# A change to a kernel

A Trainium2 kernel in raw Bass. Each change is traced through the code before it is run; then its result is given, and at the end why.

## The inputs

From the reference program:

~~~python
D_MODEL = 1024
BATCH = 1
SEQ = 256
DEPTH = 1
D_MIX = D_MODEL
D_CONV = D_MIX // 2
CONV_GROUPS = 8
CONV_GROUP_DIM = D_CONV // CONV_GROUPS
CONV_WIDTH = 3
GDN_HEADS = 4
GDN_HEAD_DIM = (D_MIX - D_CONV) // GDN_HEADS
GDN_WIDTH = GDN_HEADS * GDN_HEAD_DIM
GDN_CONV_WIDTH = 4
GDN_CHUNK = 64
D_FF = 2816
NORM_EPS = 1e-6
D_IN_PROJ = 3 * D_CONV + 4 * GDN_WIDTH + 2 * GDN_HEADS
CONV_DIM = 1024
CONV_KERNEL = 31
N_HEADS = 8
QK_NOPE_DIM = 128
QK_ROPE_DIM = 64
V_HEAD_DIM = 128
Q_LORA_RANK = 384
KV_LORA_RANK = 256
ROPE_THETA = 10000.0
Q_BLOCK = 128
D_FF_2 = 4 * D_MODEL
N_BRANCHES = 2
EPS = 1e-6
IN_WIDTHS = (2 * CONV_DIM, Q_LORA_RANK, KV_LORA_RANK, QK_ROPE_DIM, N_BRANCHES * D_MODEL)
IN_DIM = sum(IN_WIDTHS)
IN_SPLIT = tuple(int(v) for v in np.cumsum(IN_WIDTHS)[:-1])
_drawn_inputs = setup_inputs
def setup_inputs(seed=0):
    out = dict(first_inputs(seed))
    for name, value in second_inputs(seed + 1).items():
        if name != "x":
            out[name + "_2"] = value
    return out
def setup_inputs(seed=0):
    import zlib
    import numpy as np
    out = dict(_drawn_inputs(seed))
    spreads = {}
    factors = {'gdn_A_log': 3.783,
     'gdn_dt_bias': 8.0,
     'gdn_out_norm': 3.848,
     'ffn2_norm': 3.378,
     'b_ada_2': 3.886,
     'g_pre_mix_2': 7.503,
     'g_post_mix_2': 8.0,
     'g_pre_mlp_2': 8.0,
     'g_post_mlp_2': 8.0,
     'conv_b_2': 52.902,
     'conv_norm_g_2': 7.974,
     'conv_norm_b_2': 64.0,
     'q_norm_g_2': 8.0,
     'kv_norm_g_2': 8.0}
    for name, (base, spread) in spreads.items():
        noise = np.random.default_rng([zlib.crc32(name.encode()), seed]).standard_normal(out[name].shape)
        drawn = base * np.exp(spread * noise) if base else spread * noise
        out[name] = __import__('jax').numpy.asarray(drawn.astype(out[name].dtype))
    for name, factor in factors.items():
        out[name] = (out[name] * factor).astype(out[name].dtype)
    return out
~~~

## The kernel

This version passes the check below. Parts that the changes do not touch are left out, as marked.

~~~python
from contextlib import ExitStack
import numpy as np
import concourse.bass as bass
from concourse import mybir
F32 = mybir.dt.float32
F32R = mybir.dt.float32r
BF16 = mybir.dt.bfloat16
I32 = mybir.dt.int32
ACT = mybir.ActivationFunctionType
ALU = mybir.AluOpType
AX_X = mybir.AxisListType.X
P = 128
T = 256
D = 1024
KT = D // P
EPS = 1e-6
# ... lines 17 to 21 left out
CH = 128
# ... lines 23 to 29 left out
ROPE = 64
# ... lines 31 to 38 left out
ATT_SCALE = float((NOPE + ROPE) ** -0.5)
SLOTS = 3
SLAB = 2048
ADA_TILES = 6 * KT
ADA_STEPS = ADA_TILES // 2
# ... lines 44 to 50 stand in the diff
    _at += _width
N_CONST = _at
N_CONST_FIRST = C["swap"]
N_CONST_BOTH = C["upper"]
VECS = {}
_rows = [0, 0, 0, 0, 0]
for _g, _name, _n in ((4, "ffn1_norm", 8), (0, "mix_norm", 8), (0, "conv_out_norm", 4), (0, "gdn_out_norm", 1),
                      (0, "ffn2_norm", 8), (0, "final_norm", 8), (0, "conv_short_w", 12), (0, "gdn_conv_w", 48),
                      (1, "g_pre_mix_2", 8), (1, "g_post_mix_2", 8), (1, "g_pre_mlp_2", 8), (1, "g_post_mlp_2", 8),
                      (1, "conv_b_2", 8), (1, "conv_norm_g_2", 8), (1, "conv_norm_b_2", 8), (1, "q_norm_g_2", 3),
                      (1, "kv_norm_g_2", 2), (1, "c_2", 8), (1, "b_ada_2", 48)):
    VECS[_name] = (_g, _rows[_g])
    _rows[_g] += _n
_rows[2] = _rows[3] = 124
STAGE_ROWS = tuple(_rows)
def constants():
    t = np.zeros((P, N_CONST), np.float32)
    p = np.arange(P)
    def put(name, a):
        t[:a.shape[0], C[name]:C[name] + a.shape[1]] = a
    put("ident", np.eye(P))
    put("ones", np.ones((P, P)))
    swap = np.zeros((P, P))
# ... lines 74 to 98 left out
    put("grp_row_of", grp.reshape(P, 32))
    put("grp_sel", sel.reshape(8, 512))
    rs = np.zeros((8, 8, P))
    for r in range(8):
        rs[r, r, :] = 1
    put("row_sel", rs.reshape(8, 1024))
    restart = np.ones((8, T))
    restart[:, ::CH] = 0
    put("restart", restart)
# ... lines 108 to 113 stand in the diff
    return t
def slab_plan():
    plan = []
# ... lines 117 to 136 left out
SEQUENCES = {
    "x_high": (("n1_xh", 8), ("n2_xh", 8), ("mo_xh", 4), ("n3_xh", 8), ("h_xh", 8), ("c_xh", 8), ("h2_xh", 8)),
    "x_low": (("n1_xl", 8), ("n2_xl", 8), ("mo_xl", 4), ("n3_xl", 8), ("h_xl", 8), ("c_xl", 8), ("h2_xl", 8)),
    "y_high": (("lat_yh", 5), ("o_yh", 8), ("w_yh", 4)),
    "y_low": (("lat_yl", 5), ("o_yl", 8), ("w_yl", 4)),
    "squares": (("n1_sq", 4), ("n2_sq", 4), ("n3_sq", 4), ("f_sq", 4)),
# ... lines 143 to 153 stand in the diff
    "hidden_silu": (("ffn1_silu", FF_STEPS), ("ffn2_silu", FF_STEPS)),
    "hidden": (("ffn1_h", FF_STEPS), ("ffn2_h", FF_STEPS), ("mlp_sq", MLP_STEPS)),
    "hidden_high": (("ffn1_fh", FF_STEPS), ("ffn2_fh", FF_STEPS), ("mlp_fh", MLP_STEPS)),
# ... lines 157 to 191 left out
        self.engine, self.semaphore, self.n = engine, semaphore, 0
# ... lines 193 to 195 left out
    def sync(self):
        self.engine.wait_ge(self.semaphore, self.n)
# ... lines 198 to 204 left out
def two_blocks(nc, a):
    with ExitStack() as ctx:
# ... lines 207 to 214 left out
        resid = sb("resid", [P, KT, T])
        xh = sb("xh", [P, KT, T], F32R)
        xl = sb("xl", [P, KT, T], F32R)
        vec = sb("vec", [P, 4 * P + STAGE_ROWS[4]])
        ada_raw = sb("ada_raw", [P, KT, 256])
        ada_sum = sb("ada_sum", [P, 256])
        ada = sb("ada", [P, ADA_TILES])
        mods = sb("mods", [P, 4, KT])
        c_act = sb("c_act", [P, KT])
        rstd = sb("rstd", [P, T])
        std = sb("std", [P, T])
# ... lines 226 to 228 left out
        hid = sb("hid", [P, 4, 2 * T])
# ... lines 230 to 232 left out
        att_col = sb("att_col", [P, 16])
# ... lines 234 to 238 left out
        def tiles(ap, n):
            return ap.rearrange("p (n t) -> p n t", n=n)
        pt_mem = ada_raw[:, :, :].rearrange("p k m -> p (k m)")
        tap_mem = tiles(pt_mem[:, 6 * P:6 * P + 2 * T], 2)
        ps = [ctx.enter_context(nc.psum_tensor(f"ps{i}", [P, 512], F32)) for i in range(8)]
# ... lines 244 to 250 stand in the diff
        def tap(k, t):
            r = k * KT + t
            return vec[:, (2 + r // 124) * P + r % 124:(2 + r // 124) * P + r % 124 + 1]
        def pair(ap):
            return ap.rearrange("p (m t) -> p m t", m=2)
        def spread(ap, n):
            return ap.unsqueeze(1).to_broadcast([ap.shape[0], n, ap.shape[1]])
# ... lines 258 to 298 left out
        qn = tiles(w_qn, KT)
        w_kn = w2(2048)
        kn = tiles(w_kn, KT)
        w_qr = w2(2048)
        qr_raw = tiles(w_qr[:, 0:1024], 4)
        qr = tiles(w_qr[:, 1024:2048], 4)
        w_v = w2(2048)
        v = tiles(w_v, 2)
        kr_raw = w2(T)
        kr = w2(T)
        cosines = w2(T)
        sines = w2(T)
        stage = tiles(lt_mat[:, 0:5 * P], 5)
        lat = tiles(w_v[:, 0:5 * T], 5)
# ... lines 313 to 318 stand in the diff
        prob_t = [pt_mem[:, n * 3 * P:(n + 1) * 3 * P] for n in range(2)]
        gate_mem = {"gate_b": tiles(con[:, N_CONST_BOTH:N_CONST_BOTH + KT * T], KT), "gate_a": qn}
        assert used["w1"] <= 17600 and used["w2"] <= 13560, used
        named = {}
        def S(name):
            name = SHARED.get(name, (name, 0))[0]
            if name not in named:
                named[name] = sem("s_" + name)
            return named[name]
        def at(name, count):
            return S(name), count + SHARED.get(name, (name, 0))[1]
        slot_loaded = [sem(f"slot{i}_loaded") for i in range(SLOTS)]
        high_done = sem("high_done")
        low_done = sem("low_done")
# ... lines 333 to 343 left out
        def _(sp):
# ... lines 345 to 350 left out
            def wide(s, slot_of, w, c0):
                free(s)
                sp.dma_start(slot(slot_of, KT), rows[w][:, :, bass.ds(c0, 256)]).then_inc(slot_loaded[slot_of % SLOTS], 16)
# ... lines 354 to 442 left out
        def _(pool):
# ... lines 444 to 447 left out
            def modulation(step):
# ... lines 449 to 453 left out
                pool.tensor_tensor(flat[:, 0:1024], flat[:, 0:1024], flat[:, 1024:2048], ALU.add).then_inc(S("ada_part"), 1)
                pool.wait_ge(*at("ada_part", step * 3 + 2))
                pool.tensor_tensor(flat[:, 0:512], flat[:, 0:512], flat[:, 512:1024], ALU.add).then_inc(S("ada_part"), 1)
                pool.wait_ge(*at("ada_part", step * 3 + 3))
                if not isinstance(step, int) or step:
                    pool.wait_ge(*at("ada_taken", step))
                pool.tensor_tensor(ada_sum[:, :], flat[:, 0:256], flat[:, 256:512], ALU.add).then_inc(S("ada_free"), 1)
            def squares(n, ready, dst):
                for b in range(4):
                    pool.wait_ge(*at(ready, b + 1))
                    pool.tensor_tensor(dst[:, 2 * b:2 * b + 2, :], resid[:, 2 * b:2 * b + 2, :], resid[:, 2 * b:2 * b + 2, :],
                                       ALU.mult).then_inc(S(n + "_sq"), 1)
# ... lines 466 to 477 left out
            for k in range(3):
                for t in range(4):
                    dst = cc if k == 0 else g_row
                    ins = pool.tensor_scalar(dst[:, t, :], mpad[:, t, k:k + T], col("conv_short_w", 4 * k + t), 0.0, ALU.mult,
                                             ALU.add)
                ps_(ins)
                ps_.sync()
                if k:
                    ps_(pool.tensor_tensor(cc[:, :, :], cc[:, :, :], g_row[:, :, :], ALU.add))
                    ps_.sync()
            pool.tensor_tensor(cc[:, :, :], cc[:, :, :], cb[:, :, :], ALU.mult).then_inc(S("short_y"), 1)
            pool.wait_ge(*at("short_y", 1))
            pool.tensor_tensor(sq[:, 4:8, :], cc[:, :, :], cc[:, :, :], ALU.mult).then_inc(S("short_sq"), 1)
# ... lines 491 to 498 stand in the diff
            magic = 12582912.0
            lim = 3.1415925
            ang, turns, part = tap_mem[:, 0, :], tap_mem[:, 1, :], w_v[:, 0:T]
            def step(ins):
                ps_(ins)
                ps_.sync()
            pool.wait_ge(*at("pos_loaded", 16))
            pool.wait_ge(*at("ada_taken", ADA_STEPS))
            step(pool.tensor_copy(ang, cosines.bitcast(I32)))
            step(pool.tensor_scalar(ang, ang, const("inv_freq", 1), 0.0, ALU.mult, ALU.add))
            for dst, quarter, shift in ((sines, 0.0, 0.0), (cosines, 0.25, float(np.float32(np.pi / 2)))):
# ... lines 510 to 518 left out
                ins = pool.tensor_scalar(dst, dst, -lim, 0.0, ALU.max, ALU.add)
                if quarter:
                    ins.then_inc(S("angles"), 1)
# ... lines 522 to 524 left out
            for group in POOL_TILES:
                pool.wait_ge(*at("glu", group[-1] // 2 + 1))
                sums = conv[:, group[0]:group[-1] + 1, :]
                for k in range(TAPS):
                    for n, t in enumerate(group):
                        if k == 0:
                            ins = pool.tensor_scalar(conv[:, t, :], upad[:, t, 0:T], tap(0, t), col("conv_b_2", t), ALU.mult,
                                                     ALU.add)
                        else:
                            ins = pool.tensor_scalar(tap_mem[:, n, :], upad[:, t, k:k + T], tap(k, t), 0.0, ALU.mult, ALU.add)
                    ps_(ins)
                    ps_.sync()
                    if k:
                        ins = pool.tensor_tensor(sums, sums, tap_mem[:, :, :], ALU.add)
# ... lines 539 to 549 left out
        def _(act):
# ... lines 551 to 561 left out
            def norm_in(n, ready, gain):
                for t in range(KT):
                    if t % 2 == 0:
                        act.wait_ge(*at(ready, t // 2 + 1))
                    act.activation(xh[:, t, :], resid[:, t, :], ACT.Copy, scale=col(gain, t)).then_inc(S(n + "_xh"), 1)
            def high_pair(n, ready, gain, b, high):
                act.wait_ge(*at(ready, b + 1))
                for t in (2 * b, 2 * b + 1):
                    act.activation(high[:, t, :], resid[:, t, :], ACT.Copy, scale=col(gain, t)).then_inc(S(n + "_xh"), 1)
            def square_pair(n, b):
                act.activation(sq[:, 2 * b:2 * b + 2, :], resid[:, 2 * b:2 * b + 2, :], ACT.Square).then_inc(S(n + "_sq"), 1)
            def root(n, src, dst, width):
                act.wait_ge(*at(n + "_stat", 1))
                act.activation(dst, src, ACT.Sqrt, scale=1.0 / width, bias=eps[0:dst.shape[0], :]).then_inc(S(n + "_std"), 1)
            def ffn(name):
                s0 = FIRST[name + "_gate"]
                def silu(count):
                    act.wait_ge(*at(name + "_gate", count))
                    act.activation(hid[:, 1, :], hid[:, 0, :], ACT.Silu).then_inc(S(name + "_silu"), 1)
                def round_hidden(count):
                    act.wait_ge(*at(name + "_h", count))
                    act.activation(fh[:, :, :], pair(hid[:, 3, :]), ACT.Copy).then_inc(S(name + "_fh"), 1)
                cast(s0 + 3)
                silu(1)
                if name == "ffn1":
                    g, r = VECS["c_2"]
                    act.wait_ge(*at("vec", 2))
                    act.activation(c_act[:, :], vec[:, g * P + r:g * P + r + KT], ACT.Silu).then_inc(S("c_act"), 1)
                cast(s0 + 4)
                round_hidden(1)
                with act.Fori(0, FF_STEPS - 1) as i:
                    s = s0 + 2
                    cast_in_loop(s + 3, i, 3, 1)
                    silu(i + 2)
                    cast_in_loop(s + 4, i, 3, 1)
                    act.wait_ge(taken, i * 3 + (s + 3))
# ... lines 598 to 604 stand in the diff
                src = a[name]
                if name == "conv_short_w" or name == "gdn_conv_w":
                    src = src[0].rearrange("k (t p) -> (k t) p", p=P)
                elif name == "final_norm":
# ... lines 609 to 622 left out
            act.wait_ge(*at("vec", 1))
# ... lines 624 to 635 left out
            def silu_qkv(n):
                act.wait_ge(*at("conv4_done", 2 * (n + 1)))
                act.activation(qkv[:, 2 * n:2 * n + 2, :], qkv[:, 2 * n:2 * n + 2, :], ACT.Silu).then_inc(S("qkv_silu"), 1)
                if n < 4:
# ... lines 640 to 642 left out
                    act.activation(sq[:, 2 * n:2 * n + 2, :], qkv[:, 2 * n:2 * n + 2, :], ACT.Square).then_inc(S("qk_sq"), 1)
# ... lines 644 to 670 left out
            for u in range(UNITS):
                act.activation(v_beta[:, u * P:(u + 1) * P], ps[2 + u // 4][:, (u % 4) * P:(u % 4 + 1) * P], ACT.Copy,
                               scale=cols[:, 8 + u:9 + u]).then_inc(S("v_nat"), 1)
# ... lines 674 to 677 left out
            for u in range(UNITS):
                dst = k_dec[:, u * P:(u + 1) * P] if u < 4 else k_be[:, (u - 4) * P:(u - 3) * P]
                scale = cols[:, 20 + u:21 + u] if u < 4 else cols[:, 28 + u - 4:29 + u - 4]
# ... lines 681 to 692 left out
            act.activation(o_t[:, :, 0:CH], tiles(ps[3][:, :], 4), ACT.Copy).then_inc(S("o_t"), 1)
            cast(s0 + 13 + 3)
            act.wait_ge(*at("o_mm", 2))
            act.activation(o_t[:, :, CH:2 * CH], tiles(ps[2][:, :], 4), ACT.Copy).then_inc(S("o_t"), 1)
            act.wait_ge(*at("o_t", 2))
            act.activation(sq[:, 0:4, :], o_t[:, :, :], ACT.Square).then_inc(S("o_sq"), 1)
            root("o", ps[3][0:8, 0:T], small[0:8, 6, :], DH)
            for n in range(2):
                act.wait_ge(*at("short_out", n + 1))
                act.wait_ge(taken, FIRST["mix_out"])
                act.activation(xh[:, 2 * n:2 * n + 2, :], cb[:, 2 * n:2 * n + 2, :], ACT.Copy).then_inc(S("mo_xh"), 1)
# ... lines 704 to 707 left out
            for n in range(2):
                act.wait_ge(*at("gdn_out", n + 1))
                act.activation(xh[:, 4 + 2 * n:6 + 2 * n, :], o_t[:, 2 * n:2 * n + 2, :], ACT.Copy).then_inc(S("mo_xh"), 1)
# ... lines 711 to 716 left out
            cast(FIRST["mix_out"] + 3 + 3)
            root("n3", ps[6][:, 0:T], std[:, :], D)
# ... lines 719 to 731 stand in the diff
                act.wait_ge(taken, s + 2)
                if n:
                    act.wait_ge(*at("glu", n))
                act.activation(hid[:, 0, :], ps[5 + 2 * (n % 2)][:, :], ACT.Sigmoid).then_inc(S("glu_sig"), 1)
# ... lines 736 to 740 left out
            for n in range(3):
                cast(s + n + 3)
                act.wait_ge(taken, s + n + 1)
                bank = ps[4 + n % 2]
                if n < 2:
                    act.activation(lat[:, 2 * n:2 * n + 2, :], pair(bank[:, :]), ACT.Copy).then_inc(S("lat"), 1)
                else:
                    act.activation(lat[:, 4, :], bank[:, 0:T], ACT.Copy).then_inc(S("lat"), 1)
                    act.activation(kr_raw, bank[:, T:2 * T], ACT.Copy).then_inc(S("lat"), 1)
            act.wait_ge(*at("lat", 4))
            act.activation(lat_sq, lat[:, :, :], ACT.Square).then_inc(S("lat_sq"), 1)
            def gate_logits(phase, n, bank):
# ... lines 753 to 755 left out
                act.activation(gate_mem[phase][:, 2 * n:2 * n + 2, :], pair(bank[:, :]), ACT.Copy).then_inc(S("logits"), 1)
            gate_logits("gate_b", 0, ps[5])
            act.wait_ge(*at("lat_stat", 1))
            act.activation(hid[:, 0, 0:T], ps[6][:, 0:T], ACT.Sqrt, scale=1.0 / Q_LAT, bias=eps).then_inc(S("lat_std"), 1)
            act.activation(hid[:, 0, T:2 * T], ps[6][:, T:2 * T], ACT.Sqrt, scale=1.0 / KV_LAT, bias=eps).then_inc(S("lat_std"), 1)
            for t in range(5):
                act.wait_ge(*at("lat_n", 1))
                gain = col("q_norm_g_2", t) if t < 3 else col("kv_norm_g_2", t - 3)
                act.activation(yh[:, t, :], lat[:, t, :], ACT.Copy, scale=gain).then_inc(S("lat_yh"), 1)
# ... lines 765 to 783 left out
            def attn_exp(h):
# ... lines 785 to 787 left out
                for qt in range(2):
                    w = (qt + 1) * P
                    o = qt * P
                    act.activation(prob[h % 2][:, o:o + w], score[h % 2][:, o:o + w], ACT.Exp,
                                   scale=ATT_SCALE, bias=att_col[:, 8 * (h % 2) + 2 + qt:8 * (h % 2) + 3 + qt],
# ... lines 793 to 830 left out
            for t in range(KT):
                act.wait_ge(*at("ln_n", t // 2 + 1))
                act.activation(conv[:, t, :], conv[:, t, :], ACT.Silu, scale=col("conv_norm_g_2", t),
                               bias=col("conv_norm_b_2", t)).then_inc(S("ln_silu"), 1)
# ... lines 835 to 881 left out
            for n in range(4):
                act.wait_ge(*at("z_bank", n + 1))
                act.activation(v_sq[:, 2 * n:2 * n + 2, :], pair(ps[n][:, :]), ACT.Square).then_inc(S("z_sq"), 1)
# ... lines 885 to 890 left out
        def _(dve):
            st = Steps(dve, s_vstep)
            def sub(s):
                n = slab_floats(s)
                dve.wait_ge(high_done, s + 1)
                dve.tensor_tensor(wl[:, s % SLOTS, 0:n], raw[:, s % SLOTS, 0:n], wh[:, s % SLOTS, 0:n].bitcast(F32),
                                  ALU.subtract).then_inc(low_done, 1)
# ... lines 898 to 901 left out
            def low_tiles(n, gain, tiles_of, high, low):
                for t in tiles_of:
                    dve.wait_ge(*at(n + "_xh", t + 1))
                    dve.scalar_tensor_tensor(low[:, t, :], resid[:, t, :], col(gain, t), high[:, t, :].bitcast(F32),
                                             ALU.mult, ALU.subtract).then_inc(S(n + "_xl"), 1)
            def add_squares(n):
                dve.wait_ge(*at(n + "_sq", 4))
                dve.tensor_reduce(std[:, :], sq.rearrange("p k t -> p t k"), AX_X, ALU.add).then_inc(S(n + "_tiles"), 1)
            def inverse(n, dst, src):
                dve.wait_ge(*at(n + "_std", 1))
                dve.reciprocal(dst, src).then_inc(S(n + "_rstd"), 1)
# ... lines 913 to 918 stand in the diff
                def gate(s, count):
                    dve.wait_ge(taken, s + 1)
                    scaled(pair(hid[:, 0, :]), ps[gate_bank]).then_inc(S(name + "_gate"), 1)
                def up(s, count):
                    dve.wait_ge(taken, s + 1)
                    scaled(pair(hid[:, 2, :]), ps[up_bank]).then_inc(S(name + "_up"), 1)
                def hidden(count):
                    dve.wait_ge(*at(name + "_silu", count))
                    dve.wait_ge(*at(name + "_up", count))
                    dve.tensor_tensor(hid[:, 3, :], hid[:, 1, :], hid[:, 2, :], ALU.mult).then_inc(S(name + "_h"), 1)
# ... lines 929 to 934 left out
                if name == "ffn1":
                    dve.wait_ge(*at("vec_turned", 2))
                    for g in range(4):
                        ins = dve.tensor_copy(vec[:, g * P:g * P + STAGE_ROWS[g]], ps[1][:, g * P:g * P + STAGE_ROWS[g]])
                    ins.then_inc(S("vec"), 1)
# ... lines 940 to 944 left out
                with dve.Fori(0, FF_STEPS - 1) as i:
# ... lines 946 to 949 left out
                    sub_in_loop(s + 4, i, 3)
                    hidden(i + 2)
# ... lines 952 to 957 stand in the diff
                    else:
                        dve.wait_ge(taken, s + 1)
                    dve.scalar_tensor_tensor(resid[:, 2 * b:2 * b + 2, :], pair(ps[b][:, :]), 0.5,
                                             resid[:, 2 * b:2 * b + 2, :], ALU.mult, ALU.add).then_inc(S(name + "_resid"), 1)
# ... lines 962 to 969 stand in the diff
            dve.wait_ge(*at("vec_turned", 1))
            dve.tensor_copy(vec[:, 4 * P:], ps[0][:, 0:STAGE_ROWS[4]]).then_inc(S("vec"), 1)
            sub(0)
            dve.wait_ge(*at("vec", 1))
            dve.wait_ge(*at("x_in", 4))
            low_tiles("n1", "ffn1_norm", range(KT), xh, xl)
# ... lines 976 to 979 left out
            low_tiles("n2", "mix_norm", (6, 7), xh, xl)
# ... lines 981 to 990 left out
            for n in range(6):
                evac(n, qkvp[:, 2 * n:2 * n + 2, 3:3 + T])
                for k in range(4):
                    for t in (2 * n, 2 * n + 1):
                        if k == 0:
                            ins = dve.tensor_scalar(qkv[:, t, :], qkvp[:, t, 0:T], col("gdn_conv_w", t), None, ALU.mult)
                        else:
                            ins = dve.scalar_tensor_tensor(qkv[:, t, :], qkvp[:, t, k:k + T], col("gdn_conv_w", 12 * k + t),
                                                           qkv[:, t, :], ALU.mult, ALU.add)
                        if k == 3:
                            ins.then_inc(S("conv4_done"), 1)
# ... lines 1002 to 1010 left out
            dve.tensor_scalar(small[0:4, 0, :], small[0:4, 0, :], a_log[:, 1:2], None, ALU.add).then_inc(S("mix_evac"), 1)
# ... lines 1012 to 1015 left out
            dve.tensor_scalar(small[0:8, 7, :], small[0:8, 7, :], const("qk_scale", 1, 8), None, ALU.mult).then_inc(S("qk_row"), 1)
# ... lines 1017 to 1076 left out
            for b in range(2):
                dve.wait_ge(*at("at_mm", b + 1))
                ins = dve.tensor_tensor(at_mat[:, b * 512:(b + 1) * 512], ps[b][:, :], dt_mat[:, b * 512:(b + 1) * 512], ALU.mult)
# ... lines 1080 to 1124 left out
            for b in range(2):
                dve.wait_ge(*at("short_spread", b + 1))
                bank = ps[(6, 0)[b]]
                for t in (2 * b, 2 * b + 1):
                    ins = dve.scalar_tensor_tensor(cb[:, t, :], cc[:, t, :], col("conv_out_norm", t),
                                                   bank[:, (t % 2) * T:(t % 2 + 1) * T], ALU.mult, ALU.mult)
                ins.then_inc(S("short_out"), 1)
# ... lines 1132 to 1146 left out
            for b in range(2):
                dve.wait_ge(*at("mo_xh", b + 3))
                dve.tensor_tensor(xl[:, 4 + 2 * b:6 + 2 * b, :], o_t[:, 2 * b:2 * b + 2, :],
                                  xh[:, 4 + 2 * b:6 + 2 * b, :].bitcast(F32), ALU.subtract).then_inc(S("mo_xl"), 1)
            for n in range(4):
                s = FIRST["mix_out"] + n
                dve.wait_ge(taken, s + 1)
                dve.tensor_tensor(resid[:, 2 * n:2 * n + 2, :], pair(ps[5 - n % 2][:, :]), resid[:, 2 * n:2 * n + 2, :],
                                  ALU.add).then_inc(S("mix_resid"), 1)
                if n < 3:
                    sub(s + 3)
                dve.wait_ge(*at("mix_resid", n + 1))
                low_tiles("n3", "ffn2_norm", (2 * n, 2 * n + 1), yh, yl)
# ... lines 1160 to 1204 stand in the diff
                for _ in range(min(n, len(taps_left))):
                    group, k = taps_left.pop(0)
                    for t in group:
                        if k == 0:
                            ins = dve.tensor_scalar(conv[:, t, :], upad[:, t, 0:T], tap(0, t), col("conv_b_2", t),
                                                    ALU.mult, ALU.add)
                        else:
                            ins = dve.scalar_tensor_tensor(conv[:, t, :], upad[:, t, k:k + T], tap(k, t), conv[:, t, :],
                                                           ALU.mult, ALU.add)
                    st(ins)
                    st.sync()
            for n in range(4):
                s = FIRST["glu"] + 2 * n
                sub(s + 3)
# ... lines 1219 to 1224 stand in the diff
                sub(s + 4)
            dve.wait_ge(*at("glu", 4))
# ... lines 1227 to 1231 left out
            dve.wait_ge(*at("lat_std", 2))
            st(dve.reciprocal(hid[:, 1, :], hid[:, 0, :]))
            st.sync()
            st(dve.tensor_tensor(lat[:, 0:3, :], lat[:, 0:3, :], spread(hid[:, 1, 0:T], 3), ALU.mult))
            dve.tensor_tensor(lat[:, 3:5, :], lat[:, 3:5, :], spread(hid[:, 1, T:2 * T], 2), ALU.mult).then_inc(S("lat_n"), 1)
# ... lines 1237 to 1248 left out
            dve.tensor_tensor(kr, kr, hid[:, 2, 0:T], ALU.add).then_inc(S("kr"), 1)
# ... lines 1250 to 1353 left out
            def gained(n, src, gain, done):
                for t in (2 * n, 2 * n + 1):
                    ins = dve.tensor_scalar(qn[:, t, :], src(t), mods[:, gain, t:t + 1], None, ALU.mult)
# ... lines 1357 to 1384 left out
            def relu(s):
                dve.wait_ge(taken, s + 1)
                dve.tensor_scalar(hid[:, 0, :], ps[4][:, :], 0.0, None, ALU.max).then_inc(S("mlp_relu"), 1)
            def rest(count):
                dve.wait_ge(*at("mlp_relu", count))
                dve.tensor_tensor(hid[:, 1, :], hid[:, 0, :], hid[:, 0, :], ALU.mult).then_inc(S("mlp_sq"), 1)
# ... lines 1391 to 1414 left out
                gained(n, lambda t: ps[t // 2][:, (t % 2) * T:(t % 2 + 1) * T], 3, "z_gained")
            inverse("z", rstd[:, :], std[:, :])
# ... lines 1417 to 1435 stand in the diff
                slab = s if slab is None else slab
                pe.wait_ge(low_done, s + 1)
                h, l = (w[:, slab % SLOTS, :].rearrange("p (k m) -> p k m", k=2) for w in (wh, wl))
                for k in range(2):
                    for m in range(KT):
                        for w, r in ((h, fh), (h, fl), (l, fh)):
                            mm = pe.matmul(ps[m // 2][:, (m % 2) * T:(m % 2 + 1) * T], w[:, k, m * P:(m + 1) * P], r[:, k, :],
                                           start=False, stop=False, skip_group_check=True)
# ... lines 1444 to 1447 left out
            def column_sums(n, src, k_tiles, out, ready, signal=True, by_pair=False):
                pe.wait_ge(*at(*ready))
                for k in range(k_tiles):
                    if by_pair and k % 2 == 0 and k:
                        pe.wait_ge(*at(ready[0], ready[1] + k // 2))
                    mm = pe.matmul(out, ones, src(k), start=(k == 0), stop=(k == k_tiles - 1), skip_group_check=True)
                if signal:
                    mm.then_inc(S(n + "_stat"), 1)
            def one(k):
                return k + 1
            def modulate(step):
# ... lines 1459 to 1462 left out
                mm.then_inc(S("ada_taken"), 1)
            def tile_sum(n):
                pe.wait_ge(*at(n + "_tiles", 1))
                pe.matmul(ps[6][:, 0:T], ones, std[:, :], start=True, stop=True, skip_group_check=True).then_inc(S(n + "_stat"), 1)
# ... lines 1467 to 1622 left out
            for h in range(HEADS):
                mm = pe.matmul(unit(ps[1], h), unit(k_be, h), unit(tt_mat, HEADS + h), start=(h == 0), stop=True,
                               skip_group_check=True)
# ... lines 1626 to 1635 left out
            for h in range(HEADS):
                pe.matmul(unit(ps[1], h), unit(tt_mat, HEADS + h), unit(v_beta, HEADS + h), start=(h == 0), stop=False,
                          skip_group_check=True)
# ... lines 1639 to 1642 left out
            for h in range(HEADS):
                pe.matmul(unit(ps[2], h), unit(state, h), q_n[:, h, CH:2 * CH], start=(h == 0), stop=False, skip_group_check=True)
                mm = pe.matmul(unit(ps[2], h), unit(v_new, HEADS + h), unit(at_mat, HEADS + h), start=False, stop=True,
                               skip_group_check=True)
# ... lines 1647 to 1649 left out
            wide(s_out, ps[5], xh, xl, "mo_xl", lambda k: k // 2 + 1, inputs=range(KT // 2))
# ... lines 1651 to 1654 left out
            wide(s_out + 1, ps[4], xh, xl, inputs=range(KT // 2))
            for n in range(4):
                if n >= 2:
                    pe.wait_ge(*at("mix_resid", n - 1))
                wide(s_out + n, ps[5 - n % 2], xh, xl, "mo_xl" if n == 0 else None, lambda k: k // 2 + 1,
# ... lines 1660 to 1672 stand in the diff
            for n in range(3):
                if n == 2:
                    pe.wait_ge(*at("lat", 1))
                wide(s + n, ps[4 + n % 2], xh, xl)
            pe.wait_ge(*at("lat", 2))
            wide(SLAB_OF["gate_b", 0], ps[5], xh, xl)
            pe.wait_ge(*at("glu", 4))
            pe.wait_ge(*at("lat_sq", 1))
            for k in range(3):
                pe.matmul(ps[6][:, 0:T], ones, lat_sq[:, k, :], start=(k == 0), stop=(k == 2), skip_group_check=True)
            for k in range(2):
                mm = pe.matmul(ps[6][:, T:2 * T], ones, lat_sq[:, 3 + k, :], start=(k == 0), stop=(k == 1), skip_group_check=True)
            mm.then_inc(S("lat_stat"), 1)
            pe.wait_ge(*at("lat", 4))
            swap = const("swap", P)
            pe.matmul(ps[7][:, 0:T], swap, kr_raw, start=True, stop=True).then_inc(S("kr_swap"), 1)
# ... lines 1689 to 1691 left out
            for n in range(3):
# ... lines 1693 to 1697 left out
                for m in range(4):
                    for k in range(3):
                        if n == 0 and m == 0:
                            pe.wait_ge(*at("lat_yl", k + 1))
                        for j, (w, r) in enumerate(((h, yh), (h, yl), (l, yh))):
                            mm = pe.matmul(ps[2 * n + m // 2][:, (m % 2) * T:(m % 2 + 1) * T], w[:, k, m * P:(m + 1) * P],
                                           r[:, k, :], start=(m % 2 == 0 and k == 0 and j == 0), stop=(k == 2 and j == 2),
                                           skip_group_check=True)
# ... lines 1706 to 1710 left out
            pe.wait_ge(*at("kr", 1))
            h, l = (w[:, s % SLOTS, :].rearrange("p (k m) -> p k m", k=2) for w in (wh, wl))
            for m in range(NH):
                for k in range(2):
                    for j, (w, r) in enumerate(((h, yh), (h, yl), (l, yh))):
                        mm = pe.matmul(ps[KEY_BANKS[m // 2]][:, (m % 2) * T:(m % 2 + 1) * T], w[:, k, m * P:(m + 1) * P],
                                       r[:, 3 + k, :], start=(m % 2 == 0 and k == 0 and j == 0), stop=(k == 1 and j == 2),
                                       skip_group_check=True)
# ... lines 1719 to 1733 left out
            def scores(h):
                if h >= 2:
                    pe.wait_ge(*at("att_max", h - 1))
                bank, off = ps[h % 2], ROPE * (h % 2)
# ... lines 1738 to 1751 left out
            def weigh(h):
# ... lines 1753 to 1755 left out
                bank = ps[4 + h % 2]
                pe.matmul(bank[:, 0:T], v[:, 0, h * P:(h + 1) * P], prob_t[h % 2][:, 0:T], start=True, stop=False,
                          skip_group_check=True)
                pe.matmul(bank[:, P:T], v[:, 1, h * P:(h + 1) * P], prob_t[h % 2][:, T:T + P], start=False, stop=True,
                          skip_group_check=True).then_inc(S("att_o"), 1)
# ... lines 1761 to 1853 left out
~~~

## The check

Each version is built for the chip and then run in the instruction-level simulator with its race detector on. The run must end, and the outputs must be finite and agree with the reference within bounds. A version can fail by a data race, a semaphore race, a deadlock, NaN or inf, wrong values, a read of memory that it has not written, or a refusal by the build. The simulator fills memory that was never written with NaN and refuses most reads of bytes that still belong to an earlier tile. The race detector takes semaphore waits and drains, with what follows from them, as order. Queue order serves between TensorE's matmuls and transposes, except in the row-tile case below; on another engine it does not order a compute instruction's write after an earlier compute instruction's read, whatever the distance. It also counts as data races, when nothing orders them, two engines on one PSUM bank and 32-partition quadrant, reads included; two matmuls from different row tiles of one tiling mode into one bank and quadrant; and two Pool instructions in which different Q7 cores both read or both write the same 16 partitions, the cores being counted from each operand's start partition. A wait on an engine's compute instruction covers its earlier compute instructions. Most reads of SBUF or PSUM bytes last written under another tensor's name are refused, padding included.

## Change 1, to the kernel above

~~~diff
--- before.py
+++ after.py
@@ -44,7 +44,7 @@
 ADA_MIX = 4
 _at = 0
 C = {}
-for _name, _width in (("ident", P), ("ones", P), ("eps", 1), ("inv_freq", 1), ("qk_scale", 1), ("swap", P),
+for _name, _width in (("ident", P), ("ones", P), ("eps", 1), ("eps_sq", 1), ("inv_freq", 1), ("qk_scale", 1), ("swap", P),
                       ("causal", 3 * P), ("upper", P), ("levels", LEVELS * P), ("row_of", 64), ("grp_row_of", 32),
                       ("row_sel", 8 * P), ("grp_sel", 4 * P), ("restart", T)):
     C[_name] = _at
@@ -108,6 +108,7 @@
     freq = 1.0 / np.power(np.float32(10000.0), np.arange(0, ROPE, 2, dtype=np.float32) / np.float32(ROPE)).astype(np.float32)
     put("inv_freq", freq.astype(np.float32)[p % (ROPE // 2)][:, None])
     put("eps", np.full((P, 1), EPS))
+    put("eps_sq", np.full((P, 1), EPS * EPS))
     qk = np.ones((8, 1))
     qk[:HEADS] = DH ** -0.5
     put("qk_scale", qk)
@@ -143,11 +144,11 @@
     "tile_sums": (("n2_tiles", 1), ("n3_tiles", 1)),
     "ffn_banks": (("ffn1_bank", 3), ("ffn2_bank", 3)),
     "sums": (("n1_stat", 1), ("n2_stat", 1), ("qk_stat", 1), ("short_stat", 1), ("o_stat", 1), ("n3_stat", 1),
-             ("f_stat", 2), ("lat_stat", 1), ("ln_stat", 1), ("y_stat", 1), ("x3_stat", 1), ("z_stat", 1)),
-    "roots": (("n1_std", 1), ("n2_std", 1), ("qk_std", 1), ("short_std", 1), ("o_std", 1), ("n3_std", 1), ("f_std", 1),
-              ("g_std", 1), ("lat_std", 2), ("ln_std", 1), ("y_std", 1), ("x3_std", 1), ("z_std", 1)),
+             ("g_stat", 1), ("f_stat", 1), ("lat_stat", 1), ("ln_stat", 1), ("y_stat", 1), ("x3_stat", 1), ("z_stat", 1)),
+    "roots": (("n1_std", 1), ("n2_std", 1), ("qk_std", 1), ("short_std", 1), ("o_std", 1), ("n3_std", 1), ("g_std", 1),
+              ("f_std", 1), ("lat_std", 2), ("ln_std", 1), ("y_std", 1), ("x3_std", 1), ("z_std", 1)),
     "inverses": (("n1_rstd", 1), ("n2_rstd", 1), ("qk_rstd", 1), ("short_rstd", 1), ("o_rstd", 1), ("n3_rstd", 1),
-                 ("f_rstd", 1), ("g_rstd", 1), ("ln_rstd", 1), ("y_rstd", 1), ("x3_rstd", 1), ("z_rstd", 1)),
+                 ("g_rstd", 1), ("f_rstd", 1), ("ln_rstd", 1), ("y_rstd", 1), ("x3_rstd", 1), ("z_rstd", 1)),
     "resid_ready": (("x_in", 4), ("ffn1_resid", 4), ("mix_resid", 4), ("ffn2_resid", 4), ("x3", 3), ("x4", 3)),
     "hidden_gate": (("ffn1_gate", FF_STEPS), ("ffn2_gate", FF_STEPS), ("mlp_relu", MLP_STEPS)),
     "hidden_up": (("ffn1_up", FF_STEPS), ("ffn2_up", FF_STEPS)),
@@ -244,7 +245,7 @@
         def const(name, width, rows=P):
             return con[0:rows, C[name]:C[name] + width]
         ident, ones = const("ident", P), const("ones", P)
-        eps = const("eps", 1)
+        eps, eps_sq = const("eps", 1), const("eps_sq", 1)
         def col(name, t, rows=P):
             g, r = VECS[name]
             return vec[0:rows, g * P + r + t:g * P + r + t + 1]
@@ -313,6 +314,8 @@
         lat_sq = tiles(w_qr[:, 0:5 * T], 5)
         v_sq = tiles(w_v, KT)
         ln_squares = tiles(w_qr, KT)
+        f_squares = tiles(w_qr, KT)
+        final_sq, final_coef = att_col[:, 0:KT], att_col[:, KT:2 * KT]
         upad_out = w_qr.rearrange("p (a n) -> p a n", a=2)
         score = [hid[:, n, 0:3 * P] for n in range(2)]
         prob = [hid[:, 2 + n, 0:3 * P] for n in range(2)]
@@ -491,8 +494,12 @@
             modulation(FF_STEPS + 2)
             with pool.Fori(0, FF_STEPS - 1) as i:
                 modulation(i + (FF_STEPS - 1 + ADA_MIX))
-            squares("f", "ffn2_resid", kn)
-            pool.wait_ge(*at("ffn2_resid", 4))
+            squares("f", "ffn2_resid", f_squares)
+            pool.wait_ge(*at("h_u", 4))
+            pool.wait_ge(*at("g_rstd", 1))
+            for b in (2, 3):
+                pool.tensor_tensor(kn[:, 2 * b:2 * b + 2, :], kn[:, 2 * b:2 * b + 2, :], spread(hid[:, 0, 0:T], 2), ALU.mult)\
+                    .then_inc(S("h_f_last"), 1)
             pool.memset(upad[:, :, 0:PAD], 0.0).then_inc(S("upads"), 1)
             pool.dma_start(cosines.bitcast(I32), a["positions_2"].to_broadcast([P, T])).then_inc(S("pos_loaded"), 16)
             c1, c2, c3 = two_pi()
@@ -598,7 +605,10 @@
                     round_hidden(i + 2)
                     cast_in_loop(s + 5, i, 3, 1)
                 if name == "ffn2":
+                    act.wait_ge(*at("final_sq", 1))
+                    act.activation(final_coef, final_sq, ACT.Sqrt, bias=eps).then_inc(S("final_coef"), 1)
                     cast(s0 + 3 * FF_STEPS + 2)
+                    act.wait_ge(*at("final_coef", 1))
             act.dma_start(con[:, 0:N_CONST_FIRST], a["table"][:, 0:N_CONST_FIRST]).then_inc(S("con"), 16)
             n_vec = 0
             for name, (g, r) in VECS.items():
@@ -719,13 +729,14 @@
             ffn("ffn2")
             for t in range(KT):
                 act.wait_ge(*at("ffn2_resid", t // 2 + 1))
-                act.activation(qn[:, t, :], resid[:, t, :], ACT.Square, scale=col("final_norm", t)).then_inc(S("fg_sq"), 1)
-            root("f", ps[6][:, 0:T], std[:, :], D)
-            act.wait_ge(*at("m2", 1))
-            act.activation(kr, kr_raw, ACT.Sqrt, scale=1.0 / D, bias=eps).then_inc(S("g_std"), 1)
+                act.activation(qn[:, t, :], resid[:, t, :], ACT.Square, scale=final_coef[:, t:t + 1]).then_inc(S("fg_sq"), 1)
+            act.wait_ge(*at("g_stat", 1))
+            act.activation(std[:, :], ps[6][:, 0:T], ACT.Sqrt, scale=1.0 / D, bias=eps_sq).then_inc(S("g_std"), 1)
             for t in range(KT):
-                act.wait_ge(*at("h_f", t + 1))
+                act.wait_ge(*(at("h_f", t // 2 + 1) if t < 4 else at("h_f_last", t // 2 - 1)))
                 act.activation(xh[:, t, :], kn[:, t, :], ACT.Identity, bias=ada[:, t:t + 1]).then_inc(S("h_xh"), 1)
+            act.wait_ge(*at("g_rstd", 1))
+            root("f", ps[6][:, T:2 * T], std[:, :], D)
             for n in range(4):
                 s = FIRST["glu"] + 2 * n
                 cast(s + 3)
@@ -913,6 +924,22 @@
                 dve.wait_ge(*at(n + "_rstd", 1))
             def scaled(dst, bank, r=rstd):
                 return dve.tensor_tensor(dst, pair(bank[:, :]), spread(r[:, :], 2), ALU.mult)
+            def modulation_vectors():
+                def vecs(name):
+                    g, r = VECS[name]
+                    return vec[:, g * P + r:g * P + r + KT]
+                dve.tensor_tensor(final_sq, vecs("final_norm"), vecs("final_norm"), ALU.mult).then_inc(S("final_sq"), 1)
+                dve.wait_ge(*at("ada_taken", ADA_STEPS))
+                g, r = VECS["b_ada_2"]
+                st(dve.tensor_tensor(ada[:, :], ps[7][:, 0:ADA_TILES], vec[:, g * P + r:g * P + r + ADA_TILES], ALU.add))
+                st.sync()
+                st(dve.scalar_tensor_tensor(mods[:, 0, :], ada[:, 8:16], 1.0, vecs("g_pre_mix_2"), ALU.add, ALU.mult))
+                dve.tensor_tensor(mods[:, 1, :], ada[:, 16:24], vecs("g_post_mix_2"), ALU.mult)
+                dve.scalar_tensor_tensor(mods[:, 2, :], ada[:, 32:40], 1.0, vecs("g_pre_mlp_2"), ALU.add, ALU.mult)
+                dve.tensor_tensor(mods[:, 3, :], ada[:, 40:48], vecs("g_post_mlp_2"), ALU.mult)
+                st.sync()
+                st(dve.tensor_tensor(mods[:, 0, :], mods[:, 0, :], vecs("final_norm"), ALU.mult))
+                st.sync()
             def ffn(name, n):
                 s0 = FIRST[name + "_gate"]
                 gate_bank, up_bank = FF_BANKS[name]
@@ -952,6 +979,9 @@
                     rest(i + 2)
                     sub_in_loop(s + 5, i, 3)
                 s = s0 + 3 * FF_STEPS - 1
+                if name == "ffn2":
+                    modulation_vectors()
+                    sub(s + 3)
                 for b in range(4):
                     if b < 3:
                         dve.wait_ge(*at(name + "_bank", b + 1))
@@ -962,8 +992,11 @@
                     if name == "ffn1" and b:
                         dve.wait_ge(*at("ffn1_resid", b))
                         low_tiles("n2", "mix_norm", (2 * b - 2, 2 * b - 1), xh, xl)
-                if name == "ffn2":
-                    sub(s + 3)
+                    if name == "ffn2":
+                        dve.wait_ge(*at("ffn2_resid", b + 1))
+                        for t in (2 * b, 2 * b + 1):
+                            ins = dve.tensor_scalar(kn[:, t, :], resid[:, t, :], mods[:, 0, t:t + 1], None, ALU.mult)
+                        ins.then_inc(S("h_u"), 1)
             dve.wait_ge(*at("x_turned", 4))
             for b in range(4):
                 dve.tensor_copy(resid[:, 2 * b:2 * b + 2, :], pair(ps[4 + b][:, :])).then_inc(S("x_in"), 1)
@@ -1160,45 +1193,19 @@
             add_squares("n3")
             sub(FIRST["mix_out"] + 3 + 3)
             ffn("ffn2", "n3")
-            dve.wait_ge(*at("ffn2_resid", 4))
+            dve.wait_ge(*at("h_u", 4))
+            inverse("g", hid[:, 0, 0:T], std[:, :])
+            for b in range(2):
+                dve.tensor_tensor(kn[:, 2 * b:2 * b + 2, :], kn[:, 2 * b:2 * b + 2, :], spread(hid[:, 0, 0:T], 2), ALU.mult)\
+                    .then_inc(S("h_f"), 1)
             for t in range(KT):
-                dve.wait_ge(*at("ffn2_resid", t // 2 + 1))
-                dve.wait_ge(*at("fg_sq", t + 1))
-                if t % 2 == 0:
-                    dve.wait_ge(*at("f_sq", t // 2 + 1))
-                dve.tensor_scalar(resid[:, t, :], resid[:, t, :], col("final_norm", t), None, ALU.mult).then_inc(S("x2_scaled"), 1)
-            dve.wait_ge(*at("ada_taken", ADA_STEPS))
-            g, r = VECS["b_ada_2"]
-            st(dve.tensor_tensor(ada[:, :], ps[7][:, 0:ADA_TILES], vec[:, g * P + r:g * P + r + ADA_TILES], ALU.add))
-            st.sync()
-            def vecs(name):
-                g, r = VECS[name]
-                return vec[:, g * P + r:g * P + r + KT]
-            dve.scalar_tensor_tensor(mods[:, 0, :], ada[:, 8:16], 1.0, vecs("g_pre_mix_2"), ALU.add, ALU.mult)
-            dve.tensor_tensor(mods[:, 1, :], ada[:, 16:24], vecs("g_post_mix_2"), ALU.mult)
-            dve.scalar_tensor_tensor(mods[:, 2, :], ada[:, 32:40], 1.0, vecs("g_pre_mlp_2"), ALU.add, ALU.mult)
-            st(dve.tensor_tensor(mods[:, 3, :], ada[:, 40:48], vecs("g_post_mlp_2"), ALU.mult))
-            st.sync()
-            inverse("f", rstd[:, :], std[:, :])
-            dve.wait_ge(*at("f_stat", 2))
-            st(dve.tensor_tensor(kr_raw, ps[5][:, 0:T], rstd[:, :], ALU.mult))
-            st.sync()
-            dve.tensor_tensor(kr_raw, kr_raw, rstd[:, :], ALU.mult).then_inc(S("m2"), 1)
-            inverse("g", hid[:, 0, 0:T], kr)
-            st(dve.tensor_tensor(hid[:, 0, 0:T], hid[:, 0, 0:T], rstd[:, :], ALU.mult))
-            st.sync()
-            dve.wait_ge(*at("x2_scaled", KT))
-            for n in range(KT + 2):
-                if n < KT:
-                    dve.scalar_tensor_tensor(kn[:, n, :], resid[:, n, :], mods[:, 0, n:n + 1], hid[:, 0, 0:T], ALU.mult,
-                                             ALU.mult).then_inc(S("h_f"), 1)
-                t = n - 2
-                if t < 0:
-                    continue
                 dve.wait_ge(*at("h_xh", t + 1))
                 dve.scalar_tensor_tensor(xl[:, t, :], kn[:, t, :], ada[:, t:t + 1], xh[:, t, :].bitcast(F32), ALU.add,
                                          ALU.subtract).then_inc(S("h_xl"), 1)
-            st(dve.tensor_tensor(resid[:, :, :], resid[:, :, :], spread(rstd[:, :], KT), ALU.mult))
+            def final_normed():
+                inverse("f", rstd[:, :], std[:, :])
+                for t in range(KT):
+                    dve.scalar_tensor_tensor(resid[:, t, :], resid[:, t, :], col("final_norm", t), rstd[:, :], ALU.mult, ALU.mult)
             dve.wait_ge(*at("upads", 1))
             taps_left = [(group, k) for group in DVE_TILES for k in range(TAPS)]
             def convolve(n):
@@ -1219,6 +1226,8 @@
                 dve.wait_ge(*at("glu_sig", n + 1))
                 dve.tensor_tensor(upad[:, 2 * n:2 * n + 2, PAD:PAD + T], pair(ps[4 + 2 * (n % 2)][:, :]), pair(hid[:, 0, :]),
                                   ALU.mult).then_inc(S("glu"), 1)
+                if n == 0:
+                    final_normed()
                 if n >= 2:
                     dve.wait_ge(*at("glu", n))
                     convolve(4)
@@ -1417,19 +1426,21 @@
             add_normed("x4", "z_gained")
         @block.tensor
         def _(pe):
-            def wide(s, bank, x, y, tile_ready=None, tile_base=0, slab=None, m_tiles=2, inputs=range(KT)):
+            def wide(s, bank, x, y, tile_ready=None, tile_base=0, slab=None, m_tiles=2, inputs=range(KT),
+                     by_tile=False):
                 slab = s if slab is None else slab
                 pe.wait_ge(low_done, s + 1)
                 n = KT * P * m_tiles
                 h, l = (w[:, slab % SLOTS, 0:n].rearrange("p (k m) -> p k m", k=KT) for w in (wh, wl))
-                for m in range(m_tiles):
-                    for k in inputs:
-                        if tile_ready is not None and m == 0:
-                            pe.wait_ge(*at(tile_ready, tile_base(k)))
-                        for j, (w, r) in enumerate(((h, x), (h, y), (l, x))):
-                            mm = pe.matmul(bank[:, m * T:(m + 1) * T], w[:, k, m * P:(m + 1) * P], r[:, k, :],
-                                           start=(m == 0 and k == 0 and j == 0), stop=(k == KT - 1 and j == 2),
-                                           skip_group_check=True)
+                order = [(m, k) for k in inputs for m in range(m_tiles)] if by_tile else \
+                    [(m, k) for m in range(m_tiles) for k in inputs]
+                for m, k in order:
+                    if tile_ready is not None and m == 0:
+                        pe.wait_ge(*at(tile_ready, tile_base(k)))
+                    for j, (w, r) in enumerate(((h, x), (h, y), (l, x))):
+                        mm = pe.matmul(bank[:, m * T:(m + 1) * T], w[:, k, m * P:(m + 1) * P], r[:, k, :],
+                                       start=(m == 0 and k == 0 and j == 0), stop=(k == KT - 1 and j == 2),
+                                       skip_group_check=True)
                 if inputs[-1] == KT - 1:
                     mm.then_inc(taken, 1)
             def deep(s, slab=None):
@@ -1660,13 +1671,18 @@
                      inputs=range(KT // 2 if n < 2 else 0, KT))
             pe.wait_ge(*at("mix_resid", 3))
             ffn("ffn2", "n3", yh, yl, ("mix_resid", 4))
-            column_sums("f", lambda k: kn[:, k, :], KT, ps[6][:, 0:T], ("f_sq", 1), by_pair=True)
-            column_sums("f", lambda k: qn[:, k, :], KT, ps[5][:, 0:T], ("fg_sq", 8))
+            for k in range(KT):
+                pe.wait_ge(*at("fg_sq", k + 1))
+                mm = pe.matmul(ps[6][:, 0:T], ones, qn[:, k, :], start=(k == 0), stop=(k == KT - 1), skip_group_check=True)
+            mm.then_inc(S("g_stat"), 1)
             for n in range(4):
                 s = FIRST["glu"] + 2 * n
                 if n >= 2:
                     pe.wait_ge(*at("glu", n - 1))
-                wide(s, ps[4 + 2 * (n % 2)], xh, xl, "h_xl" if n == 0 else None, one)
+                wide(s, ps[4 + 2 * (n % 2)], xh, xl, "h_xl" if n == 0 else None, one, by_tile=(n == 0))
+                if n == 0:
+                    pe.wait_ge(*at("g_std", 1))
+                    column_sums("f", lambda k: f_squares[:, k, :], KT, ps[6][:, T:2 * T], ("f_sq", 1), by_pair=True)
                 wide(s + 1, ps[5 + 2 * (n % 2)], xh, xl)
             s = FIRST["lat"]
             pe.wait_ge(*at("glu", 3))
~~~

### Trace

1. Hunks in order.
- Constants: `eps_sq` is added as one column of `con`, with its `put`.
- SHARED: `f_stat` 2 becomes `g_stat` 1 and `f_stat` 1, and g goes before f in `roots` and `inverses`.
- Aliases: `f_squares` over `w_qr`, `final_sq` and `final_coef` over `att_col`.
- Pool: squares go to `f_squares`; `kn` tiles 4..7 are scaled, signalled on `h_f_last`.
- ACT: `final_coef` is a Sqrt inside ffn2; `fg_sq` uses it as scale. The g root reads `ps[6][:, 0:T]`, and the f root moves to `ps[6][:, T:2T]`, after the `h_xh` loop.
- DVE: `modulation_vectors` and `sub(s + 3)` come before the ffn2 residual. `h_u` writes `kn`, the g inverse goes to `hid`, and `final_normed` runs in glu trip 0.
- PE: `wide` gains `by_tile`; g sums go to `ps[6][:, 0:T]`; f sums come after the first glu slab, in `ps[6][:, T:2T]`.

2. Is the algebra the same? The old combined factor was rstd_f · 1/sqrt(mean(fn²x²)·rstd_f² + eps). That equals 1/sqrt(mean(fn²x²) + eps·(mean(x²) + eps)), or 1/sqrt(mean((fn² + eps)x²) + eps²). `final_coef = Sqrt(final_sq + eps)` squares back to fn² + eps, and the root adds `bias=eps_sq`. `mods[:, 0]` is multiplied by `final_norm`, which supplies fn. The values agree.

3. Are the new small operands written before being read? DVE writes `final_sq` in `att_col[:, 0:8]` and signals it. ACT waits `final_sq` 1, writes columns 8..15, and waits `final_coef` 1 before the fg squares. That wait matters for a [P,1] scale, because the Trainium skill's VectorE page says an accumulator output used as the next ScalarE op's scale is read stale without a semaphore; here it stands. `eps_sq` sits before `swap`, so `N_CONST_FIRST` covers it in the first table load. The new widths fit: `w_qr` is 2048 = 8·256 floats.

4. Can `modulation_vectors` hang? DVE waits `ada_taken` 24 before `sub(s + 3)` and the residual. Pool's loop runs steps i + 14 for i = 0..9, ending at 23, and does not depend on the residual. The PE `modulate` calls are in lines left out; the visible code shows no PE wait that needs glu slab 2 before the last ada step. `ada` is synced by `st` before use. `mods[:, 0]` is synced before its in-place product, and synced again before `h_u`. Nothing visible closes a cycle.

5. Shared counts. In `sums`, PE signals g then f, matching the table. In `roots`, ACT does g then f. In `inverses`, DVE does `inverse("g")`, then `inverse("f")` in `final_normed`. `h_f` gets 2 increments, and ACT waits t // 2 + 1 = 1, 1, 2, 2. `h_f_last` gets 2, and for t = 4..7 the waits are t // 2 - 1 = 1, 1, 2, 2. These agree.

6. Do `std` and `hid` clash? ACT writes `std` for g, DVE reads it, and ACT waits `g_rstd` 1 before the f root overwrites it. `hid[:, 0, 0:T]` is read by Pool for b = 2, 3. The sigmoid that overwrites it comes after ACT's `h_f_last` 2 wait on the same queue. Closed by `at("h_f_last", t // 2 - 1)`.

7. Is the `resid` overwrite in `final_normed` ordered after its readers? Pool's squares precede the PE f sums, hence `f_stat`, `f_std` and `f_rstd`. ACT's fg squares precede `g_stat`. DVE's own `h_u` reads precede `g_rstd`. Each is carried by `inverse("f")`, which waits `f_std` and then `f_rstd`.

8. PSUM bank 6, PE against ACT, first user pair. PE writes g sums at 0:T and ACT reads after `g_stat`. PE then does `pe.wait_ge(*at("g_std", 1))` before the f sums with start at T:2T. Clearing bits for the bank does not erase data, and the g read is finished. This pair is ordered.

9. Bank 6, next pair: what orders ACT's f root read before PE's next write? The glu loop by hand:
- n = 0: `wide(glu, ps[4])`, wait `g_std`, f sums into `ps[6][:, T:2T]` with `f_stat`, then `wide(glu + 1, ps[5])`.
- n = 1: `if n >= 2` is false, so there is no `glu` wait. The bank is 4 + 2·(1 % 2) = 6, so `wide(glu + 2, ps[6], xh, xl)` writes `ps[6]`, starting with `start=True` at columns 0:T and later covering T:2T.
- n = 2: only here does PE wait `glu` 1.

The sole wait inside the n = 1 call is `low_done >= glu + 3`.

10. Could `low_done` carry ACT's root? The increment comes from `sub(glu + 2)`. With s = s0 + 3·FF_STEPS - 1, `sub(s + 3)` runs before the ffn2 residual. The glu loop's first sub is `sub(s + 3)`, that is slab glu + 3, so all counts up to glu + 3 are produced earlier. ACT's matching `cast(s0 + 3 * FF_STEPS + 2)` is inside `ffn`, also before the root. So neither step follows `act.activation(std, ps[6][:, T:2 * T], ACT.Sqrt, ...)`.

11. Could `h_xl` carry it? `h_xl` follows `h_xh`, and the f root is issued after all `h_xh` instructions. It also waits `f_stat`, which PE signals after the n = 0 waits. There is no wait on `f_std` or `f_rstd` on PE before the n = 1 write. In the earlier code the root preceded `m2`, `h_f` and `h_xl`, so the first glu matmul was behind it; that chain is gone.

12. Consequence: PE only has the 48 matmuls of slab glu + 1 between `f_stat` and writing bank 6. ACT reads bank 6, all quadrants, with nothing ordering the pair. Elapsed time is not order for the detector, and the Trainium skill's PSUM page requires a semaphore guard by bank and quadrant. The T:2T columns are also overwritten later, so it is a plain write-after-read hazard as well.

13. The remaining places. `by_tile` order keeps start only at m = 0, k = 0, j = 0, and the m = 1 columns then find clear bits and overwrite. The `h_xl` wait at m = 0 precedes m = 1 for each k. `ps[7]` is read by DVE before `h_xl`, so glu's later use of it is ordered.

14. Weighing. The algebra, counts, scratch reuse and progress hold where visible. The bank 6 read by the f root against `wide(glu + 2, ps[6])` is unordered on every schedule and is met before any output is compared. The forecast is a data race on PSUM bank 6 between ScalarE and TensorE.

Verdict before the run: it fails with a data race (chance of passing: 4 in 100).

### Result

The version failed with a data race.

~~~text
PsumBankConflict: PSUM bank conflict (core 0): PE WRITE(ps6) and the earlier Activation READ(ps6) both use PSUM bank 6, partitions 0-31, and nothing orders them: the earlier instruction is Activation instruction #267 and engine PE is only synchronized with Activation instructions through #266.
Prior Instruction I-1287 : ACT Activation wait:S[s_sums]>=8 out=[dt.float32@std_set:[[256, 128], [1, 256]]] in=[dt.float32@ps6_set+256:[[512, 128], [1, 256]], dt.float32@con_set+256:[[3684, 128], [1, 1]], 0.0009765625, 0] func=ActivationFunctionType.Sqrt  update:S[s_roots]++1
Current Instruction I-5036 :  PE Matmult wait:S[low_done]>=88 out=[dt.float32@ps6_set:[[512, 128], [1, 256]]] in=[dt.float32r@xh_set:[[2048, 128], [1, 256]], dt.float32r@wh_set:[[6144, 128], [1, 128]]] start_tensor_calc=True stop_tensor_calc=False tile_size=(128, 128) tile_position=(0, 0) 
~~~

## Trying a fix

Steps 9 to 12 found this fault. Activation #267 is the f root: it reads `ps6` from column 256 after `s_sums` 8. The PE Matmult behind `low_done` 88 is the first of `wide(glu + 2, ps[6])`, while PE knows Activation only through #266. PE must wait for `f_std` 1 there.

~~~diff
--- before.py
+++ after.py
@@ -1680,4 +1680,6 @@
                 if n >= 2:
                     pe.wait_ge(*at("glu", n - 1))
+                if n == 1:
+                    pe.wait_ge(*at("f_std", 1))
                 wide(s, ps[4 + 2 * (n % 2)], xh, xl, "h_xl" if n == 0 else None, one, by_tile=(n == 0))
                 if n == 0:
~~~

The f root increments `f_std` on completion, so the wait puts the bank 6 write after its read. In `roots`, six counts precede `g_std`, making `f_std` 1 a wait for 8. No cycle arises: `f_stat` is signalled in trip 0, and the root stands before ACT's glu casts and sigmoids. No count or space changes. The remaining risk is a fault behind the first one, in left-out users of `w_qr`, `att_col` or `resid`, or in the values. Chance of passing: 83 in 100.

The patched version passed the check.

The run confirms that the `f_std` wait orders the f root's bank 6 read before the n = 1 write; the patched version was not run on a chip. It cures the fault with the one order that was missing. It gives up the overlap of that root with slab glu + 2's matmuls. The printed lines show no second place to mend.

## Why change 1 failed

The rule that decides is in the check: two engines on one PSUM bank and quadrant need an order, reads included. The Trainium skill's PSUM page makes a simultaneous access a hardware error and asks for a semaphore.

Before the change the f root led through `f_rstd`, `m2`, `h_f` and `h_xl` to the first glu matmul. On a chip 48 matmuls lie between signal and write, so the read likely finishes first, but nothing guarantees it (not run).

The trace in hindsight. Step 9 decided it, and steps 10 and 11 excluded `low_done` and `h_xl` as carriers. Recounted: 2·8·3 = 48 matmuls, f is the eighth of `sums` and of `roots`, and the ada loop ends at 14 + 9 = 23. Step 4 rested partly on left-out `modulate` lines. The patched version keeps the moved `modulation_vectors`, the algebra and the shared counts and passes, so the doubt in step 4 closes for the simulator, and the run bears out steps 2 and 5 as far as the check tests them.

To carry over. When a PSUM read is moved later, off the chain that fed the next matmuls, follow that bank to TensorE's next write and name the wait that carries the read there; waits that start only at a later loop trip do not cover the first reuse.
